# A change to a kernel

A Trainium2 kernel in Tile. Each change is traced through the code before it is run; then its result is given, and at the end why.

## The inputs

From the reference program:

~~~python
D_MODEL = 1024
BATCH = 1
SEQ = 128
DEPTH = 2
DEC_BATCH = 1
DEC_SEQ = 512
PAST_LEN = 128
GRID_W = 64
N_AB = (DEPTH + 1) // 2
N_C = DEPTH // 2
MLA_HEADS = 8
QK_NOPE_DIM = 64
QK_ROPE_DIM = 32
V_HEAD_DIM = 64
Q_LORA_RANK = 384
KV_LORA_RANK = 256
ROPE_BASE = 10000.0
ROPE_AXIS_DIM = QK_ROPE_DIM // 2
Q_BLOCK = 128
ATTN_SCALE = (QK_NOPE_DIM + QK_ROPE_DIM) ** -0.5
GMLP_GROUPS = 8
GMLP_CHUNK = 128
GMLP_WIDTH = D_MODEL // 2
GMLP_GROUP_DIM = GMLP_WIDTH // GMLP_GROUPS
QA_END = Q_LORA_RANK
KVA_END = QA_END + KV_LORA_RANK
KPE_END = KVA_END + QK_ROPE_DIM
IN_AB = KPE_END + 2 * GMLP_WIDTH
MIX_AB = MLA_HEADS * V_HEAD_DIM + GMLP_WIDTH
POOL_WINDOWS = (2, 4, 8, 16)
POOL_GROUP_DIM = D_MODEL // len(POOL_WINDOWS)
D_FF = 4 * D_MODEL
N_MOD = 6
EPS = 1e-6
kernel_name = 'hybrid_mla_gmlp_pool_diffusion_step'
_first_inputs = setup_inputs
_narrow_inputs = setup_inputs
~~~

The reference program's inputs, by name, type and shape:

~~~text
x_prompt: float32 [1, 128, 1024]
x_sample: float32 [1, 512, 1024]
cache_ckv: float32 [1, 1, 128, 256]
cache_kpe: float32 [1, 1, 128, 32]
c: float32 [1, 1024]
c_ctx: float32 [1024]
w_mod: float32 [2, 1024, 6144]
b_mod: float32 [2, 6144]
norm1_g: float32 [2, 1024]
norm2_g: float32 [2, 1024]
w_in_ab: float32 [1, 1024, 1696]
q_a_g: float32 [1, 384]
kv_a_g: float32 [1, 256]
w_q_b: float32 [1, 384, 768]
w_kv_b: float32 [1, 256, 1024]
gmlp_v_g: float32 [1, 512]
w_spatial: float32 [1, 8, 128, 128]
b_spatial: float32 [1, 8, 128]
w_out_ab: float32 [1, 1024, 1024]
w_pool: float32 [1, 4, 256, 256]
pool_scale: float32 [1, 1024]
w_ff1: float32 [2, 1024, 4096]
w_ff2: float32 [2, 4096, 1024]
final_g: float32 [1024]
~~~

## The kernel

This version passes the check below. Parts that the changes do not touch are left out, as marked.

~~~python
from contextlib import ExitStack
import numpy as np
import concourse.bass as bass
import concourse.tile as tile
from concourse import mybir
from concourse._compat import with_exitstack
from concourse.masks import make_identity
F32 = mybir.dt.float32
F32R = mybir.dt.float32r
AF = mybir.ActivationFunctionType
ALU = mybir.AluOpType
AX = mybir.AxisListType
PSUM = bass.MemoryType.PSUM
DRAM = bass.MemoryType.DRAM
D = 1024
KD = D // 128
NS, NP = 512, 128
T = NS + NP
NT = T // 128
NH = 8
NOPE, ROPE, VD = 64, 32, 64
RQ, RKV = 384, 256
GW = 512
FF = 4096
FB = 4
NFB = FF // (128 * FB)
PAST = 128
NKEY = PAST + T
EPS = 1e-6
SCALE = float((NOPE + ROPE) ** -0.5)
# ... lines 31 to 40 stand in the diff
KV_LAG = 1
KV_AT = {0: 0, 2: 3, 5: 6}
def segs(c):
    out = []
    if c[0] < NS:
        out.append((c[0], min(c[1], NS), 0))
    if c[1] > NS:
        out.append((max(c[0], NS), c[1], 1))
    return out
def run_gen(g):
    for _ in g:
        pass
class Background:
    def __init__(self):
        self.q = []
    def add(self, g):
        self.q.append(g)
    def step(self, n=1):
        while n > 0 and self.q:
            try:
                if next(self.q[0]) == "stop":
                    return
                n -= 1
            except StopIteration:
                self.q.pop(0)
    def drain(self):
        while self.q:
            self.step(1 << 30)
class Weights:
    def __init__(self, nc, raw):
        self.nc, self.raw = nc, raw
        self.items, self.loaded, self.done = [], 0, 0
        self.raw_live, self.raw_cap, self.tiles, self.live, self.cap = 0, RAWB, {}, 0, 0
        self.raws = {}
        self.slots = None
        self.caps = {}
        self.lo = nc.vector
        self.own = {}
# ... lines 79 to 81 left out
    def add(self, key, loads, size, use=None):
        self.items.append((key, loads, size, use))
    def loads(self):
        while self.loaded < len(self.items):
            key, loads, size, use = self.items[self.loaded]
            self.raw_cap = self.caps.get(key, self.raw_cap)
            if self.raw_live + len(loads) > self.raw_cap:
                return
            ts = []
            for src, shape in loads:
                t = self.raw.tile([128, 1024], F32, tag="raw", name="raw")
                n = int(np.prod(shape))
                v = t[:, 0:n]
                if len(shape) == 2:
                    v = v.rearrange("p (k n) -> p k n", k=shape[0])
                self.nc.sync.dma_start(out=v, in_=src)
                ts.append(t)
            self.raw_live += len(loads)
            self.raws[self.loaded] = ts
            self.loaded += 1
    def pump(self, n=1):
        if self.skip:
            self.skip = False
            return
        while n > 0 and self.done < len(self.items):
            key, loads, size, use = self.items[self.done]
            own = self.own.get(key)
            if use is None and own is None and self.live >= self.cap or key == self.hold:
                return
            self.loads()
            if self.done not in self.raws:
                return
            ts = self.raws.pop(self.done)
            if use is None:
                if own is None:
                    w = self.slots.tile([128, 2, 1024], F32R, tag="w", name="w")
                    self.live += 1
                else:
                    w = own()
                r = ts[0][:, 0:size]
                self.nc.scalar.activation(out=w[:, 0, 0:size], in_=r, func=AF.Copy)
                lo = self.nc.gpsimd if key[0] in self.slow else self.lo
                lo.tensor_tensor(
                    out=w[:, 1, 0:size], in0=r, in1=w[:, 0, 0:size].bitcast(F32), op=ALU.subtract
                )
                self.tiles[key] = w
                rest = None
            else:
                rest = use(ts)
            self.done += 1
            for f in self.later:
                f[0] -= 1
            self.flush(0)
            if rest:
                self.skip = False
                d = self.done
                self.pump()
                rest()
                self.skip = self.done > d
            self.used(len(loads))
            n -= 1
    def used(self, n):
        self.raw_live -= n
        self.loads()
    def flush(self, n=1 << 30):
        due = [f for f in self.later if f[0] <= n]
        self.later = [f for f in self.later if f[0] > n]
        for f in due:
            f[1]()
    def need(self, key):
        while key not in self.tiles:
            self.skip = False
            d = self.done
            self.pump(1)
            assert self.done > d, (key, self.items[self.done][0], self.live)
        return self.tiles[key]
    def free(self, key):
        del self.tiles[key]
        self.live -= key not in self.own
@with_exitstack
def body(ctx, tc, a):
    nc = tc.nc
    mm = nc.tensor.matmul
    act = nc.scalar.activation
    vec = nc.vector
    enter = ctx.enter_context
    enter(tc.manual_schedule())
    def pool(name, bufs, side=None, space=None):
# ... lines 170 to 172 left out
        if space is not None:
            kw["space"] = space
        s = ExitStack()
        p = s.enter_context(tc.tile_pool(name=name, bufs=bufs, **kw))
# ... lines 177 to 180 left out
    rawp, s_raw = pool("rawp", RAWB)
    sc, s_sc = pool("sc", 5)
    dr, s_dr = pool("dr", 1, space=DRAM)
    psa, s_psa = pool("psa", 1, space=PSUM)
    st = Weights(nc, rawp)
    bg = Background()
    def hl(hi, lo, src):
        act(out=hi, in_=src, func=AF.Copy)
        vec.tensor_tensor(out=lo, in0=src, in1=hi.bitcast(F32), op=ALU.subtract)
# ... lines 190 to 196 left out
    ones = const.tile([128, 1], F32, name="ones")
# ... lines 198 to 211 left out
    vec.tensor_scalar(out=sl, in0=sl, scalar1=1.0, scalar2=None, op0=ALU.add)
# ... lines 213 to 215 left out
    vec.tensor_tensor(out=cs[:, :, 0:2], in0=cvec, in1=sl, op=ALU.mult)
    modc = {}
# ... lines 218 to 235 left out
    def mod_end(l, g):
        ps = mod_ps.pop((l, g))
        row = sc.tile([128, 512], F32, tag="modrow", name="modrow", bufs=1)
# ... lines 239 to 254 left out
        modc[l, j] = m
# ... lines 256 to 273 left out
    mod0_row = sc.tile([128, 512], F32, tag="modrow", name="mod0_row", bufs=1)
# ... lines 275 to 281 left out
        ps = mod0_ps[:, half]
# ... lines 283 to 294 left out
    def mod0_cols(f, p):
        row = rows0.pop(f)
# ... lines 297 to 316 left out
    def vmod_use(l, j, k):
        def use(ts):
            if k == 0:
                mod_ps[l, j] = [rawp.tile([128, 1024], F32, tag="raw", name=f"acc{c}") for c in range(2)]
            acc, raw = mod_ps[l, j], ts[0]
# ... lines 322 to 334 left out
    def vmod_sum(l, j):
        acc = mod_ps.pop((l, j))
        ps = psa.tile([128, 512], F32, tag="mod", name="mod_ps")
# ... lines 338 to 342 left out
        row = sc.tile([128, 512], F32, tag="modrow", name="modrow", bufs=1)
        vec.tensor_copy(row, ps)
        mod_ps[l, j] = row
    def vmod_end(l, j):
        row = mod_ps.pop((l, j))
        pt = psa.tile([128, 4, 4, 32], F32, tag="mod", name="vmod_pt")
        for i in range(4):
            nc.tensor.transpose(pt[:, i, :, :].rearrange("p q n -> p (q n)"), row[:, tok(i)], ident)
        m = const.tile([128, 8, 2], F32, name=f"mod{l}{j}")
        for h in range(2):
            b = V["b_mod", l][:, 8 * j + 4 * h:8 * j + 4 * h + 4]
            vec.tensor_tensor(
                out=m[:, 4 * h:4 * h + 4, :], in0=pt[:, :, 2 * h:2 * h + 2, 0],
                in1=b.unsqueeze(2).to_broadcast([128, 4, 2]), op=ALU.add,
            )
        mod_done(l, j, m)
    def vmods(l):
        for j in range(6):
            for k in range(KD):
                w = a["w_mod"][l, k * 128:(k + 1) * 128, j * 1024:(j + 1) * 1024]
                yield ("mod", l, j, k), [(w, (1024,))], 0, vmod_use(l, j, k)
            yield None
    def tok(t):
        return slice(t * 128, (t + 1) * 128)
# ... lines 367 to 388 left out
    st.hold = ("mod", 0, 1, 0)
# ... lines 390 to 393 left out
    def add_w1(l, b):
        k = 0
        while k < KD:
            n = 1 if (l, b) == (0, 0) and k < 4 else 2
            W1.add(("w1", l, b, k))
            st.add(("w1", l, b, k), [(rows(a["w_ff1"][l], k, n, b * 512, 512), (n, 512))], n * 512)
            k += n
    def add_w2(l, b):
        for k in range(FB):
            r = (b * FB + k) * 128
            st.add(("w2", l, b, k), [(a["w_ff2"][l, r:r + 128, :], (1024,))], 1024)
    for l in range(2):
        add_w1(l, 0)
        vm = vmods(1)
        for b in range(1, NFB + 1):
# ... lines 409 to 412 left out
            if l == 0:
                ws, st.items[n0:] = st.items[n0:], []
                for i, w in enumerate(ws):
                    st.items.append(w)
                    v = next(vm, None) if VM_AT[0] <= 8 * b + i < VM_AT[1] else None
                    if v:
                        st.items.append(v)
                        st.caps.setdefault(v[0], RAWB - 2)
    def new_x():
        hs = [xp.tile([128, 4, T], F32, tag="X", name=f"x{i}") for i in range(2)]
# ... lines 423 to 430 left out
    tq = right.tile([128, 2, T], F32, name="tq")
    junk = tq.rearrange("p a t -> p (a t)")[:, 0:1024]
    xr = right.tile([128, KD, T], F32, tag="vn", name="xr")
# ... lines 434 to 443 left out
    st.loads()
    def rsqrt_cols(ss, n, dim, nm, scale=1.0):
        y, t, v = (sc.tile([128, 8], F32, tag="m", name=nm + i, bufs=10)[:, 0:n] for i in "ytv")
        vec.tensor_scalar(out=v, in0=ss, scalar1=1.0 / dim, scalar2=EPS, op0=ALU.mult, op1=ALU.add)
        act(out=y, in_=v, func=AF.Sqrt)
        vec.reciprocal(y, y)
        vec.tensor_tensor(out=t, in0=y, in1=v, op=ALU.mult)
        vec.scalar_tensor_tensor(out=t, in0=t, scalar=-0.5, in1=y, op0=ALU.mult, op1=ALU.mult)
        vec.scalar_tensor_tensor(out=y, in0=t, scalar=1.5, in1=y, op0=ALU.add, op1=ALU.mult)
        if scale != 1.0:
            vec.tensor_scalar(out=y, in0=y, scalar1=scale, scalar2=None, op0=ALU.mult)
        return y
    def subtiles(c):
        n = c[1] - c[0]
        out = [(o, 0) for o in range(0, n - 127, 128)]
        if n % 128:
            out.append((n - 128, 128 - n % 128))
        return out
    def spread(R, y, c):
        for j, (o, skip) in enumerate(subtiles(c)):
            mm(
# ... lines 465 to 467 left out
    class Norm:
        n_made = 0
        def __init__(self, x, c, eng=None):
            self.x, self.c, self.n = x, c, c[1] - c[0]
            self.eng = eng or nc.gpsimd
            self.wait, self.pairs = [], None
            Norm.n_made += 1
            self.seen, self.last = 0, []
            self.nm = f"nrm{Norm.n_made}"
            self.psum = lambda: psa.tile([128, 512], F32, tag="a", name="R_ps")
        def new(self, nm):
            return sc.tile([128, 332], F32, tag="n", name=nm)[:, 0:self.n]
        def square(self, k):
            if self.pairs is None:
                q = self.new("sq")
            else:
                if self.seen % 2 == 0:
                    self.pairs.append(new_hc("sq").bitcast(F32))
                q = self.pairs[-1][:, self.seen % 2, 0:self.n]
            act(out=q, in_=self.x[k][:, self.c[0]:self.c[1]], func=AF.Square)
            self.add()
# ... lines 489 to 495 stand in the diff
            else:
                self.last.append(q)
        def add(self):
            for q in self.wait:
                self.eng.tensor_tensor(out=self.acc, in0=self.acc, in1=q, op=ALU.add)
            self.wait = []
# ... lines 502 to 512 stand in the diff
            spread(self.R, y, self.c)
            yield
    def new_hc(nm):
        return hp.tile([128, 2, HW], F32R, tag="h", name=nm)
    def new_h(nm):
        return hp.tile([128, T], F32R, tag="h", name=nm)
    def norm_h(N, s, sh, H):
        x, c = N.x, N.c
        yield from N.rest()
        ts = []
        for k in range(KD + 1):
            if k < KD:
                t = N.new("ht")
                ts.append(t)
                H.append(new_hc(f"h{k}"))
                for c0, c1, m in segs(c):
                    v = slice(c0 - c[0], c1 - c[0])
                    vec.scalar_tensor_tensor(
                        out=t[:, v], in0=x[k][:, c0:c1], scalar=s[:, k, m:m + 1], in1=N.R[:, v],
                        op0=ALU.mult, op1=ALU.mult,
                    )
                    act(out=H[k][:, 0, v], in_=t[:, v], func=AF.Identity, bias=sh[:, k, m:m + 1])
            if k:
                for c0, c1, m in segs(c):
                    v = slice(c0 - c[0], c1 - c[0])
                    vec.scalar_tensor_tensor(
                        out=H[k - 1][:, 1, v], in0=ts[k - 1][:, v], scalar=sh[:, k - 1, m:m + 1],
                        in1=H[k - 1][:, 0, v].bitcast(F32), op0=ALU.add, op1=ALU.subtract,
                    )
                yield
    wk, s_wk = pool("wk0", 4, side="right")
    st.slow = SLOW
    st.slots, st.cap = wk, 4
    for k in range(2):
        st.own["wkv", k] = lambda k=k: wkv_t[k]
    C0 = ((0, 332), (332, T))
# ... lines 549 to 551 left out
    vec.tensor_scalar(out=b1, in0=V["b_mod", 0][:, 8:16], scalar1=1.0, scalar2=None, op0=ALU.add)
# ... lines 553 to 556 left out
    spread(misc[:, 0:NP], rx[:, 4:], (NS, T))
    H = [(new_h(f"hh{k}"), new_h(f"hl{k}")) for k in range(KD)]
    s, sh = modc[0, 1, "s"], modc[0, 0]
    def first_h(k):
        for c0, c1, m, R in ((0, NS, 0, Rx), (NS, T, 1, misc[:, 0:NP])):
            hi, lo = (t[:, c0:c1] for t in H[k])
            xv, b = xr[:, k, c0:c1], sh[:, k, m:m + 1]
            vec.scalar_tensor_tensor(
                out=xv, in0=x[k][:, c0:c1], scalar=s[:, k, m:m + 1], in1=R, op0=ALU.mult, op1=ALU.mult
# ... lines 566 to 570 left out
    def low(k, m):
        c0, c1 = (0, NS) if m == 0 else (NS, T)
        vec.scalar_tensor_tensor(
            out=H[k][1][:, c0:c1], in0=xr[:, k, c0:c1], scalar=sh[:, k, m:m + 1],
            in1=H[k][0][:, c0:c1].bitcast(F32), op0=ALU.add, op1=ALU.subtract,
        )
    def mm3(ps, st_, mv, first, last):
        mm(ps, lhsT=st_[0], rhs=mv[0], start=first, stop=False)
        mm(ps, lhsT=st_[0], rhs=mv[1], start=False, stop=False)
        mm(ps, lhsT=st_[1], rhs=mv[0], start=False, stop=last)
    def z_block(nm, items, n, pre=None):
        ps = [psp.tile([128, 512], F32, tag="z", name=f"{nm}_ps") for _ in range(NT)]
        for k0, nk in items:
            w = st.need((nm, k0))
            for k in range(k0, k0 + nk):
# ... lines 586 to 588 left out
                for t in range(NT):
                    mm3(
                        ps[t][:, 0:n],
                        (H[k][0][:, tok(t)], H[k][1][:, tok(t)]),
# ... lines 593 to 596 left out
                    if t == 2:
                        bg.step(2)
            st.free((nm, k0))
            if k0 != items[-1][0]:
                st.pump(2)
# ... lines 602 to 605 left out
    ps_kv = [psp.tile([128, 512], F32, tag="z", name="kv_ps") for _ in range(NT)]
    def kv_step(k):
# ... lines 608 to 611 left out
        for t in range(NT):
            mm3(
                ps_kv[t][:, 0:n],
                (H[k][0][:, tok(t)], H[k][1][:, tok(t)]),
# ... lines 616 to 619 left out
        if k == k0 + kv_k[k0] - 1:
            st.free(("kv", k0))
    st.pump(2)
    for f in range(KD + KV_LAG):
        if f < KD:
            if f < KD - 1:
                while f + 1 not in rows0:
                    st.pump()
# ... lines 628 to 631 left out
        if f + 1 in KV_AT:
            st.pump()
# ... lines 634 to 637 left out
    st.pump(2)
    kvt = right.tile([128, 6, RKV + 128], F32, tag="vn", name="kvt")
    nc.sync.dma_start(out=kvt[:, 0, 0:RKV], in_=a["cache_ckv"])
    xs = dr.tile([128, KD, T], F32, name="xs")
# ... lines 642 to 654 left out
    def kv_post():
        nc.sync.dma_start(out=a["new_kpe"], in_=kpe[:, NT, :])
        rot = sc.tile([128, 332], F32, tag="n", name="rot")[:, 0:256].rearrange("p (a t f) -> p a t f", a=2, t=4)
        vec.tensor_tensor(out=rot[:, 0], in0=kpe[:, 1:5, :], in1=kcs[:, 0], op=ALU.mult)
# ... lines 659 to 663 left out
        vec.tensor_tensor(out=kpe[:, 1:5, :], in0=rot[:, 0], in1=rot[:, 1], op=ALU.add)
# ... lines 665 to 711 left out
    bg.drain()
# ... lines 713 to 752 left out
    bg.drain()
# ... lines 754 to 759 left out
            junk = sc.tile([128, 512], F32, tag="modrow", name="junk5", bufs=1)
# ... lines 761 to 773 left out
    Q, last = [], []
    def late(*now):
        for lo, t, hi in last:
# ... lines 777 to 802 left out
    bg.drain()
# ... lines 804 to 814 left out
        vec.scalar_tensor_tensor(out=u, in0=p, scalar=V["b_s"][:, g:g + 1], in1=u, op0=ALU.add, op1=ALU.mult)
# ... lines 816 to 830 left out
    for hp_ in range(NH // 2):
        for c0 in (0, 384):
# ... lines 833 to 842 left out
            for e in range(2):
                r = slice(64 * e, 64 * e + 64)
                hi, lo = (t[r, 2 * hp_ + e, c0:c0 + 384] for t in kT)
# ... lines 846 to 865 left out
    at, s_at = pool("at", 1, side="right")
# ... lines 867 to 869 left out
    PTp = rawp.tile([128, 2, 128], F32, tag="raw", name="PTp")
    O, G = {}, {}
    cell = {}
# ... lines 873 to 879 left out
        ps = ps_s.tile([128, 2, 512], F32, tag="s", name="s_ps")
# ... lines 881 to 898 left out
        cell[i] = ps
# ... lines 900 to 903 left out
        ps = cell[i]
# ... lines 905 to 911 left out
        cell[i] = (v, m)
# ... lines 913 to 929 left out
        cell[i] = (P, m)
# ... lines 931 to 955 left out
    def transposes(i):
        kind, h, t = steps[i]
        todo = []
        if kind == "s":
            P = cell.pop(i)[0]
            part = PT[h % 2].rearrange("p t j n -> p (t j n)")
            for j in range(5):
# ... lines 963 to 966 left out
                if b % 4 == 3:
                    v = slice((b - 3) * 128, (b + 1) * 128)
                    todo.append((part[:, v], cell["pt"]))
            return todo
        pt = t_bank()
        if kind == "p":
            P = cell.pop(i)[0]
            for e in range(2):
                nc.tensor.transpose(pt[:, tok(e)], P[:, tok(e)], ident)
            todo.append((PTp, pt[:, 0:256].rearrange("p (j n) -> p j n", j=2)))
        else:
            G[h] = [new_hc(f"g{h}{ci}") for ci in range(2)]
# ... lines 979 to 983 left out
            for src, c0, c1 in ((pt, 0, 384), (p2, 384, T)):
                for ci, c in enumerate(C0):
                    a0, a1 = max(c0, c[0]), min(c1, c[1])
                    if a0 < a1:
                        hi, lo = (G[h][ci][:, i_, a0 - c[0]:a1 - c[0]] for i_ in range(2))
                        late.append((hi, lo, src[:, a0 - c0:a1 - c0]))
            cell["late"] = late
        return todo
    events = {}
    def pair(ps, n, j, p_, first, last):
        for e in range(2):
            rhs = PT[e][:, :, j, :] if n == NS else PTp[:, e, :]
            mm(
                ps[64 * e:64 * e + 64, 0:n], lhsT=vv[:, j, 2 * p_ + e, :], rhs=rhs,
                start=first, stop=last, tile_position=(0, 64 * e),
            )
    def heads_out(p_, ps, t0, n):
        o = out_tiles(p_)
        los = []
        for ci, c in enumerate(C0):
            a0, a1 = max(t0, c[0]), min(t0 + n, c[1])
            if a0 < a1:
                src = ps[:, a0 - t0:a1 - t0]
                hi, lo = (o[ci][:, j, a0 - c[0]:a1 - c[0]] for j in range(2))
                act(out=hi, in_=src, func=AF.Copy)
                los.append((hi, lo, src))
        return lows_of(los)
    def values(i, now):
        kind, h, t = steps[i]
        if kind == "s" and h % 2 and t == 3:
            ps = psa.tile([128, 512], F32, tag="a", name="o_ps")
            cell["o"] = ps
            for j in range(SPLIT):
                pair(ps, NS, j, h // 2, j == 0, False)
        elif kind == "p":
            ps = cell.pop("o")
            for j in range(SPLIT, 5):
                pair(ps, NS, j, h, False, j == 4)
            events.setdefault(now, []).append(lambda: heads_out(h, ps, 0, NS))
        elif kind == "g":
            ps = psa.tile([128, 512], F32, tag="mod" if h == NH // 2 - 1 else "a", name="op_ps")
            pair(ps, NP, 5, h, True, True)
            events.setdefault(now, []).append(lambda: heads_out(h, ps, NS, NP))
    def lows_of(todo):
        def f():
            for hi, lo, src in todo:
                vec.tensor_tensor(out=lo, in0=src, in1=hi.bitcast(F32), op=ALU.subtract)
        return f
    n_st = len(steps)
    st.raw_cap = RAWB - 1
    st.hold = "wo", 0
    LAG, turn = 3, [0]
    def copy(out, src):
        turn[0] += 1
        (vec.tensor_copy if turn[0] % 2 else nc.scalar.copy)(out, src)
    for i in range(n_st + LAG + 2):
# ... lines 1040 to 1042 left out
        if i % 3 != 2:
            st.pump()
# ... lines 1045 to 1052 left out
        for hi, lo, src in cell.pop("late", ()):
            act(out=hi, in_=src, func=AF.Copy)
            vec.tensor_tensor(out=lo, in0=src, in1=hi.bitcast(F32), op=ALU.subtract)
        for f in events.pop(i, ()) if i < n_st + LAG else ():
            f()()
        for n, (out, src) in enumerate(todo):
            copy(out, src)
# ... lines 1060 to 1069 left out
    st.slots, st.cap, st.hold, st.raw_cap = fw, 8, None, RAWB
    for k in range(4):
        st.own["w1", 0, 0, k] = lambda: fa.tile([128, 2, 512], F32R, tag="aa", name="w1h")
    for i in sorted(events):
        st.pump(2)
# ... lines 1075 to 1079 left out
    def residual(ps, d, c, gate, col=None):
        for c0, c1, m in segs(c):
            xv = x[d][:, c0:c1]
            p0 = col(c0) if col else c0 - c[0]
            vec.scalar_tensor_tensor(
                out=xv, in0=ps[:, p0:p0 + c1 - c0], scalar=gate[:, d, m:m + 1], in1=xv, op0=ALU.mult, op1=ALU.add
            )
    def bank(nm, n):
        return psm.tile([128, 512], F32, tag="m", name=nm)[:, 0:n]
    OG = [O[k] if k < 4 else G[k - 4] for k in range(8)]
    H = [[], []]
    for ci, c in enumerate(C0):
        n = c[1] - c[0]
        N = Norm(x, c)
        for d0, nd in ((0, 6), (6, 2)) if ci == 0 else ((d, 1) for d in range(KD)):
            pss = [bank("wo_ps", n) for _ in range(nd)]
            for j, k in enumerate(wo_k):
                w = st.need(("wo", k))
                for d in range(d0, d0 + nd):
                    mm3(
                        pss[d - d0],
                        (w[:, 0, tok(d)], w[:, 1, tok(d)]),
                        (OG[k][ci][:, 0, 0:n], OG[k][ci][:, 1, 0:n]),
                        j == 0,
                        j == 7,
                    )
                if d0 == KD - 1:
                    st.free(("wo", k))
                if ci and j % 4 == 1:
                    bg.step(3)
            for d in range(d0, d0 + nd):
                residual(pss[d - d0], d, c, modc[0, 2])
                N.square(d)
            if ci and d0 >= 3:
# ... lines 1114 to 1140 stand in the diff
            aa = A[b, f]
            r = fr.tile([128, 2, 352], F32, tag="r", name="r").rearrange("p a n -> p (a n)")
            for ci, ps in pss:
                c = C[ci]
                rv = r[:, c[0]:c[1]]
                act(out=rv, in_=ps, func=AF.Relu)
                vec.tensor_tensor(out=rv, in0=rv, in1=ps, op=ALU.mult)
            lo, hi = C[pss[0][0]][0], C[pss[-1][0]][1]
            act(out=aa[:, 0, lo:hi], in_=r[:, lo:hi], func=AF.Copy)
            vec.tensor_tensor(
                out=aa[:, 1, lo:hi], in0=r[:, lo:hi], in1=aa[:, 0, lo:hi].bitcast(F32), op=ALU.subtract
            )
        def down(b, d, c, ps=None, last=True):
            first = ps is None
            if first:
                ps = bank("dn_ps", c[1] - c[0])
            for k in range(FB):
                w = st.need(("w2", l, b, k))
                mm3(
                    ps,
                    (w[:, 0, tok(d)], w[:, 1, tok(d)]),
                    (A[b, k][:, 0, c[0]:c[1]], A[b, k][:, 1, c[0]:c[1]]),
                    first and k == 0,
                    last and k == FB - 1,
                )
            return ps
        def free1(b):
# ... lines 1168 to 1185 stand in the diff
        f2 = 0
        while f2 < NFB:
            if f1 < NFB and f1 < f2 + 2:
# ... lines 1189 to 1217 stand in the diff
                    st.pump()
                    for c in C:
                        residual(down(f2, d, c), d, c, modc[l, 5])
            else:
                for c in CL:
                    for d in range(KD):
                        st.pump()
                        residual(down(f2, d, c), d, c, modc[l, 5])
                        per_d(c, d)
                    per_c(c)
            for k in range(FB):
                st.free(("w2", l, f2, k))
            f2 += 1
    C1 = ((0, 324), (324, T))
    hg = {}
    PDs = {}
    cnt = const.tile([128, 4, 4, 8], F32, name="cnt")
    nc.gpsimd.dma_start(out=cnt, in_=a["cnt"])
# ... lines 1236 to 1241 stand in the diff
        return c0 - (C0[0][1] - HALO) + (0 if c0 < NS else PAD)
    def pool_h(ci):
        N = norms[C0[ci]]
        c, s, sh = N.c, modc[1, 1, "s"], modc[1, 0]
        yield from N.rest()
        for g in G_ORDER:
            for k in (2 * g, 2 * g + 1):
                t = N.new("pt")
                vec.tensor_tensor(out=t, in0=x[k][:, c[0]:c[1]], in1=N.R, op=ALU.mult)
                for c0, c1, m in segs(c):
                    v = slice(c0 - c[0], c1 - c[0])
                    p0 = pcol(ci, c0)
                    act(
                        out=hg[ci, g][:, k % 2, p0:p0 + c1 - c0], in_=t[:, v], func=AF.Identity,
# ... lines 1256 to 1268 stand in the diff
        j0 = pcol(ci, c[0]) - W // 2
        L = pcol(ci, c[1] - 1) + W // 2 - j0
        cur, w, i = hg[ci, g][:, :, j0:j0 + L], 1, 0
        if eng is nc.gpsimd:
            if ci:
                own = [rawp.tile([128, 1024], F32, tag="raw", name=f"win{j}") for j in range(2)]
                own = [t[:, 0:2 * HW].rearrange("p (k n) -> p k n", k=2) for t in own]
            else:
                own = [new_hc(f"win{j}").bitcast(F32) for j in range(2)]
        while w < W:
            L -= w
            if eng is nc.gpsimd:
                nxt = own[i % 2][:, :, 0:L]
            else:
                nxt = fr.tile([128, 2, 352], F32, tag="r", name="win")[:, :, 0:L]
            eng.tensor_tensor(out=nxt, in0=cur[:, :, 0:L], in1=cur[:, :, w:w + L], op=ALU.add)
            cur, w, i = nxt, 2 * w, i + 1
            yield
        cell["win", g] = cur
    def pool_diff(ci, g):
        c = C1[ci]
        W = 2 << g
        src = cell.pop(("win", g)) if g else None
        p0 = pcol(ci, c[0])
        L = pcol(ci, c[1] - 1) + 1 - p0
        hv = hg[ci, g][:, :, p0:p0 + L]
        dif = new_hc(f"dif{g}").bitcast(F32)[:, :, 0:L]
        PDs[ci, g] = dif
        ends = [at_ for at_ in (0, NS) if c[0] <= at_ < c[1]]
        if g == 0:
            prev = hg[ci, g][:, :, p0 - 1:p0 - 1 + L]
            vec.tensor_tensor(out=dif, in0=prev, in1=hv, op=ALU.subtract)
            for at_ in ends:
                v = pcol(ci, at_) - p0
                nc.gpsimd.memset(dif[:, :, v:v + 1], 0.0)
            yield
            return
        vec.scalar_tensor_tensor(out=dif, in0=src, scalar=1.0 / W, in1=hv, op0=ALU.mult, op1=ALU.subtract)
        for e, n, at_ in ((0, 1, 0), (1, 2, NS - PAD), (3, 1, T - PAD)):
            if c[0] <= at_ < c[1]:
                v0 = pcol(ci, at_) - p0
                d_, s_, h_ = (
                    t[:, :, v0:v0 + 2 * PAD * n].rearrange("p k (e m) -> p k e m", e=n)[:, :, :, 0:PAD]
                    for t in (dif, src, hv)
                ) if n > 1 else (t[:, :, v0:v0 + PAD].unsqueeze(2) for t in (dif, src, hv))
                cb = cnt[:, g, e:e + n, :].unsqueeze(1).to_broadcast([128, 2, n, PAD])
                vec.tensor_tensor(out=d_, in0=s_, in1=cb, op=ALU.mult)
                vec.tensor_tensor(out=d_, in0=d_, in1=h_, op=ALU.subtract)
        yield
    def pool_vec(ci):
        hgen = pool_h(ci)
        for _ in range(5):
            yield next(hgen)
        run_gen(windows(ci, 3, nc.gpsimd))
        yield from hgen
        for g in G_ORDER[1:]:
            if g:
                yield from windows(ci, g, vec)
            yield from pool_diff(ci, g)
        yield from pool_diff(ci, 3)
    def final_tile(t, fg):
        y = rawp.tile([128, D], F32, tag="raw", name="y")
        ss = sc.tile([128, 8], F32, tag="m", name="ssy", bufs=10)
        ps = []
        for q in range(2):
            p = bank("y_ps", 512)
            ps.append(p)
# ... lines 1336 to 1338 left out
        yield
        vec.tensor_tensor(out=ss[:, 2:3], in0=ss[:, 0:1], in1=ss[:, 1:2], op=ALU.add)
        r = rsqrt_cols(ss[:, 2:3], 1, D, f"ry{t}")
        yield
        for q in range(2):
            v = slice(512 * q, 512 * q + 512)
            vec.scalar_tensor_tensor(out=y[:, v], in0=ps[q], scalar=r, in1=fg[:, v], op0=ALU.mult, op1=ALU.mult)
        nc.sync.dma_start(out=a["y"][tok(t), :], in_=y)
        yield
    def final(c):
        if c[0] == 0:
            fg = rawp.tile([128, D], F32, tag="raw", name="fg")
            nc.sync.dma_start(out=fg, in_=a["final_g"].to_broadcast([128, D]))
            cell["fg"] = fg
        for t in range(c[0] // 128, c[1] // 128):
            bg.add(final_tile(t, cell["fg"]))
        if c[1] == T:
            bg.drain()
    def pool_mm(ci, N):
        c = C1[ci]
        p0 = pcol(ci, c[0])
        L = pcol(ci, c[1] - 1) + 1 - p0
        for g in G_ORDER[1:] + G_ORDER[:1]:
            for m in range(2):
                ps = bank("pool_ps", L)
                for k in range(2):
                    mm(
                        ps, lhsT=wp[g][:, k, tok(m)], rhs=PDs[ci, g][:, k, :],
                        start=(k == 0), stop=(k == 1),
# ... lines 1368 to 1373 stand in the diff
        src = a["w_pool"].rearrange("g (k p) n -> p g k n", p=128)
        for g in G_ORDER[1:] + G_ORDER[:1]:
# ... lines 1376 to 1384 stand in the diff
            if c == C0[1]:
                norms[c].pairs = []
# ... lines 1387 to 1396 stand in the diff
            for g in G_ORDER:
                hg[0, g] = new_hc(f"hg{g}").bitcast(F32)
# ... lines 1399 to 1439 stand in the diff
    return np.ascontiguousarray(v.reshape(-1, 128).T)
def _tables():
    f = np.float32
    t = np.arange(NS)
    inv = (f(10000.0) ** (-np.arange(0, 16, 2, dtype=f) / f(16))).astype(f)
    ang = np.stack([(t // 64).astype(f)[:, None] * inv, (t % 64).astype(f)[:, None] * inv], axis=1)
    cos, sin = np.cos(ang).astype(f), np.sin(ang).astype(f)
    c = np.stack([cos, cos], axis=2).reshape(NS, ROPE)
    s = np.stack([-sin, sin], axis=2).reshape(NS, ROPE)
    kcs = np.stack([c, s]).reshape(2, NS // 128, 128, ROPE).transpose(2, 0, 1, 3)
    tq = np.ones((128, 2, T), f)
    for par, (pe, sw) in enumerate(((64, 96), (0, 32))):
        tq[pe:pe + 32, par, 0:NS] = c.T
        tq[sw:sw + 32, par, 0:NS] = s.T
        tq[sw:sw + 32, par, NS:T] = 0.0
    cnt = np.zeros((4, 4, 8), f)
    for g, w in enumerate((2, 4, 8, 16)):
        for e, n in ((0, NS), (2, NP)):
            tt = np.arange(n)
            k = np.clip(tt + w // 2, 0, n) - np.clip(tt - w // 2, 0, n)
            cnt[g, e] = f(1) / k[:8].astype(f)
            cnt[g, e + 1] = f(1) / k[-8:].astype(f)
    cnt = np.broadcast_to(cnt, (128, 4, 4, 8))
    return np.ascontiguousarray(kcs), tq, np.ascontiguousarray(cnt)
def kernel(**inputs):
    import concourse.bacc as _bacc
    from concourse.bass_utils import run_bass_kernel_spmd as _run
    i = {k: np.asarray(v) for k, v in inputs.items()}
    kcs, tq, cnt = _tables()
    w_q = i["w_q_b"][0].reshape(RQ, NH, NOPE + ROPE)
    nope, pe = w_q[..., :NOPE], w_q[..., NOPE:]
    sw = pe.reshape(RQ, NH, 2, 2, 8)[:, :, :, ::-1].reshape(RQ, NH, ROPE)
    even = np.concatenate([nope, pe, sw], axis=-1)
    odd = np.concatenate([pe, sw, nope], axis=-1)
    w_qx = np.stack([even[:, 0::2], odd[:, 1::2]], axis=2).reshape(RQ, NH * 128)
    w_kv = i["w_kv_b"][0].reshape(RKV, NH, 2, 64).transpose(0, 2, 1, 3).reshape(RKV, 1024)
    vecs = []
    for l in range(2):
        vecs += [_cols(i["b_mod"][l]), _cols(i["norm1_g"][l]), _cols(i["norm2_g"][l])]
    vecs += [_cols(i["pool_scale"][0]), _cols(i["q_a_g"][0]), i["b_spatial"][0].T]
    arrays = {
# ... lines 1481 to 1500 left out
        "cnt": cnt,
    }
    outs = {"y": (T, D), "new_ckv": (NP, RKV), "new_kpe": (NP, ROPE)}
# ... lines 1504 to 1520 left out
~~~

## The check

Each version is built for the chip and then run in the instruction-level simulator with its race detector on. The run must end, and the outputs must be finite and agree with the reference within bounds. A version can fail by a data race, a semaphore race, a deadlock, NaN or inf, wrong values, a read of memory that it has not written, or a refusal by the build. The simulator fills memory that was never written with NaN and refuses most reads of bytes that still belong to an earlier tile. Tile gives a tile its slot at its first write; tiles of one tag take their slots in the order in which the code first writes them, while other ready work may be reordered; a deadlock over slots is found when the kernel is built.

## Change 1, to the kernel above

~~~diff
--- before.py
+++ after.py
@@ -31,10 +31,14 @@
 PAD = 8
 HW = 340
 RAWB = 5
-POOL_AT = 5
+POOL_AT = 6
 MID_AT = 5
+WIDE = 4
+NLAST = 2
+STEPS = (4,) * 8
+TURNS = '11w', '', '1w', '0w11', '0w11', '0110', '011', '011', '01', '1', '1', '1', '1', '111', '111', '', ''
 VM_LAG = 3, 4
-AHEAD = 4
+AHEAD = (4, 4), (1, 1, 1, 1, 1, 1, 2)
 SPLIT = 3
 SLOW = "ws", "wkv"
 VM_AT = 11, 64
@@ -489,7 +493,7 @@
             self.seen += 1
             if self.seen == 1:
                 self.acc = q
-            elif self.seen < KD - 1:
+            elif self.seen <= KD - NLAST:
                 self.wait.append(q)
                 if self.eng is nc.gpsimd:
                     self.add()
@@ -502,11 +506,12 @@
         def rest(self):
             sub = subtiles(self.c)
             yield "stop"
+            self.add()
             ps = self.psum()
             cols = ps[:, 400:400 + len(sub)]
             for j, (o, _) in enumerate(sub):
                 for i, q in enumerate([self.acc] + self.last):
-                    mm(cols[:, j:j + 1], lhsT=q[:, o:o + 128], rhs=ones, start=(i == 0), stop=(i == 2))
+                    mm(cols[:, j:j + 1], lhsT=q[:, o:o + 128], rhs=ones, start=(i == 0), stop=(i == len(self.last)))
             y = rsqrt_cols(cols, len(sub), D, self.nm)
             self.R = ps[:, 0:self.n]
             yield "stop"
@@ -1114,27 +1119,25 @@
                 st.pump()
         bg.add(norm_h(N, modc[0, 4, "s"], modc[0, 3], H[ci]))
         bg.step()
-    def mlp(l, C, H, lead, CL, per_d, per_c, mid, tick=None):
+    def mlp(l, C, H, lead, CL, per_d, per_c, mid, tick=None, turn=None):
         A = {}
-        def up(b, f, ci, tick=None):
+        def up(b, fs, ci, tick=None):
             n = C[ci][1] - C[ci][0]
-            ps = bank("up_ps", n)
+            pss = [bank("up_ps", n) for _ in fs]
             for k in range(KD):
-                if k == 4 and tick:
-                    tick()
-                key = ("w1", l, b, k)
-                o = f * 128
+                if tick:
+                    tick(k)
+                key, o = ("w1", l, b, k), 0
                 if key not in W1:
-                    key, o = ("w1", l, b, k - 1), o + 512
+                    key, o = ("w1", l, b, k - 1), 512
                 w = st.need(key)
-                mm3(
-                    ps,
-                    (w[:, 0, o:o + 128], w[:, 1, o:o + 128]),
-                    (H[ci][k][:, 0, 0:n], H[ci][k][:, 1, 0:n]),
-                    k == 0,
-                    k == KD - 1,
-                )
-            return ps
+                for f, ps in zip(fs, pss):
+                    v = slice(o + f * 128, o + f * 128 + 128)
+                    mm3(
+                        ps, (w[:, 0, v], w[:, 1, v]), (H[ci][k][:, 0, 0:n], H[ci][k][:, 1, 0:n]),
+                        k == 0, k == KD - 1,
+                    )
+            return pss
         def square_relu(b, f, pss):
             if (b, f) not in A:
                 A[b, f] = fa.tile([128, 2, T], F32R, tag="aa", name="aa")
@@ -1168,18 +1171,32 @@
             for k in range(KD):
                 if ("w1", l, b, k) in W1:
                     st.free(("w1", l, b, k))
+        def lead_tick(ci, k):
+            if turn and ci == 0:
+                turn(TURNS[k + 1])
+            else:
+                bg.step(STEPS[k])
         while not H[0]:
             bg.step()
         for ci in range(2):
-            for i in range(lead):
-                ps = up(i // FB, i % FB, ci, lambda: bg.step(3))
-                bg.step(4)
-                square_relu(i // FB, i % FB, [(ci, ps)])
-                if mid and not ci:
-                    mid(i)
-                if ci and i % FB == FB - 1:
-                    free1(i // FB)
-                st.pump()
+            i = 0
+            while i < lead:
+                n = WIDE if i == 0 else 1
+                b, fs = i // FB, [(i + j) % FB for j in range(n)]
+                pss = up(b, fs, ci, (lambda k: lead_tick(ci, k)) if n > 1 else lambda k: bg.step(3 * (k == 4 and not (turn and ci == 0))))
+                for j in range(n):
+                    if turn and ci == 0:
+                        turn(TURNS[9 + i + j])
+                    else:
+                        bg.step(4)
+                    square_relu(b, fs[j], [(ci, pss[j])])
+                    if mid and not ci:
+                        mid(i + j)
+                    if not (turn and n > 1 and ci == 0):
+                        st.pump()
+                i += n
+                if ci and i % FB == 0:
+                    free1(b)
             if ci == 0:
                 bg.drain()
         f1 = lead // FB
@@ -1189,29 +1206,32 @@
                 for f in range(FB):
                     pss = []
                     for ci in range(2):
-                        pss.append((ci, up(f1, f, ci)))
+                        pss.append((ci, up(f1, [f], ci)[0]))
                         st.pump()
                     square_relu(f1, f, pss)
                 free1(f1)
                 f1 += 1
                 continue
             if tick and f2 == NFB - 2:
-                for c in C:
-                    n = AHEAD if c is C[0] else 1
-                    for d0 in range(0, KD, n):
+                for c, sizes in zip(C, AHEAD):
+                    d0 = 0
+                    for n in sizes:
                         pss = []
                         for d in range(d0, d0 + n):
                             pss.append(down(f2, d, c, None, False))
-                            if n > 1:
+                            if c is C[0]:
                                 st.pump()
-                        tick(c)
+                        if c is C[1] and d0 + n == KD:
+                            for k in range(FB):
+                                st.free(("w2", l, f2, k))
+                        tick(c, d0)
                         for d in range(d0, d0 + n):
                             residual(down(f2 + 1, d, c, pss[d - d0]), d, c, modc[l, 5])
                             per_d(c, d)
+                        d0 += n
                     per_c(c)
-                for b in (f2, f2 + 1):
-                    for k in range(FB):
-                        st.free(("w2", l, b, k))
+                for k in range(FB):
+                    st.free(("w2", l, f2 + 1, k))
                 return
             if f2 < NFB - 1:
                 for d in range(KD):
@@ -1236,6 +1256,10 @@
     norms = {}
     G_ORDER = (3, 2, 1, 0)
     HALO = 16
+    H1 = [[], []]
+    def later_h(i):
+        yield from norm_h(N[i], modc[1, 4, "s"], modc[1, 3], H1[i])
+    g0 = later_h(0)
     def pcol(ci, c0):
         if ci == 0:
             return c0 + PAD
@@ -1256,13 +1280,18 @@
                         scale=s[:, k, m:m + 1], bias=sh[:, k, m:m + 1],
                     )
                 yield
+    def keep():
+        n = C0[0][1]
+        row = sc.tile([128, 512], F32, tag="modrow", name="halo", bufs=1)
+        cell["halo"] = row[:, 0:8 * HALO].rearrange("p (g k n) -> p g k n", g=4, k=2)
+        for g in G_ORDER:
+            nc.gpsimd.tensor_copy(cell["halo"][:, g], hg[0, g][:, :, pcol(0, n - HALO):pcol(0, n)])
     def next_h():
-        n = C0[0][1]
         for g in G_ORDER:
             hg[1, g] = fa.tile([128, 2, 352], F32, tag="aa", name=f"hh{g}")
             for z0 in (pcol(1, NS - 1) + 1, pcol(1, T - 1) + 1):
                 nc.gpsimd.memset(hg[1, g][:, :, z0:z0 + PAD], 0.0)
-            nc.gpsimd.tensor_copy(hg[1, g][:, :, 0:HALO], hg[0, g][:, :, pcol(0, n - HALO):pcol(0, n)])
+            nc.gpsimd.tensor_copy(hg[1, g][:, :, 0:HALO], cell["halo"][:, g])
     def windows(ci, g, eng):
         c = C1[ci]
         W = 2 << g
@@ -1368,6 +1397,8 @@
                     )
                 residual(ps, 2 * g + m, c, modc[1, 2, "p"], lambda c0: pcol(ci, c0) - p0)
                 N.square(2 * g + m)
+                if ci == 0 and m:
+                    st.pump()
     N = {}
     wp = {}
     def load_wp():
@@ -1376,9 +1407,21 @@
             wp[g] = new_hc(f"wp{g}").bitcast(F32).rearrange("p a n -> p (a n)")[:, 0:512]
             wp[g] = wp[g].rearrange("p (k n) -> p k n", k=2)
             nc.sync.dma_start(out=wp[g], in_=src[:, g])
-    def tick0(c):
-        if c == C0[1]:
+    def tick0(c, d):
+        if c == C0[0]:
+            return
+        if d != POOL_AT:
             bg.step(3)
+            return
+        bg.drain()
+        st.flush()
+        keep()
+        st.lo = nc.gpsimd
+        st.caps["w1", 1, 0, 0] = RAWB
+        N[0] = Norm(x, C1[0], vec)
+        pool_mm(0, N[0])
+        bg.add(g0)
+        bg.step()
     def per_d0(c, d):
         if d == 0:
             norms[c] = Norm(x, c)
@@ -1387,10 +1430,8 @@
         norms[c].square(d)
         if c == C0[1]:
             bg.step(3)
-            if d == POOL_AT:
-                bg.drain()
-                N[0] = Norm(x, C1[0], vec)
-                pool_mm(0, N[0])
+            if d >= POOL_AT:
+                st.pump()
     def per_c0(c):
         if c == C0[0]:
             load_wp()
@@ -1399,41 +1440,30 @@
                 nc.gpsimd.memset(hg[0, g][:, :, 0:PAD], 0.0)
             bg.add(pool_vec(0))
     mlp(0, C0, H, FB, C0, per_d0, per_c0, None, tick0)
-    H = [[], []]
+    H = H1
     N[1] = Norm(x, C1[1], vec)
     norms[C0[1]].psum = lambda: bank("R_ps", 512)
-    g0, g1 = norm_h(N[0], modc[1, 4, "s"], modc[1, 3], H[0]), pool_vec(1)
-    def go(g, n=1):
-        for _ in range(n):
-            next(g)
-    st.flush()
+    next_h()
+    g1 = pool_vec(1)
     st.raw_cap = RAWB
     st.caps["w1", 1, 1, 2] = RAWB - 2
-    go(g0, 2)
-    next_h()
-    st.pump(2)
-    go(g0, 3)
-    go(g1, 2)
-    go(g0)
-    st.pump(2)
-    go(g0)
-    go(g1)
-    st.lo = nc.gpsimd
-    for _ in range(4):
-        go(g0)
-        st.pump()
-    st.lo = vec
-    run_gen(g0)
-    bg.add(g1)
+    def turn1(what):
+        for t in what:
+            if t in "01":
+                next((g0, g1)[int(t)], None)
+            else:
+                st.lo = nc.gpsimd if t == "w" else vec
+                st.pump()
+                st.lo = vec
+    turn1(TURNS[0])
     def mid1(i):
-        if i == 3:
-            bg.drain()
+        if i == MID_AT:
+            turn1("1" * 30)
             st.raw_cap = RAWB
             st.loads()
-        if i == MID_AT:
             pool_mm(1, N[1])
             bg.add(norm_h(N[1], modc[1, 4, "s"], modc[1, 3], H[1]))
-    mlp(1, C1, H, 2 * FB, ((0, 384), (384, T)), lambda c, d: bg.step(2), lambda c: final(c), mid1)
+    mlp(1, C1, H, 2 * FB, ((0, 384), (384, T)), lambda c, d: bg.step(2), lambda c: final(c), mid1, None, turn1)
     for s_ in (s_psm, s_fw, s_fa, s_fr, s_psa, s_dr, s_sc, s_raw, s_xp, s_hp, s_const):
         s_.close()
 def _cols(v):
~~~

### Trace

1. The hunks in order.
 - Constants: `POOL_AT` 6, `WIDE` 4, `NLAST`, `STEPS`, `TURNS`, `AHEAD` as two size lists.
 - `Norm.square`/`rest`: test `self.seen <= KD - NLAST`, an extra `self.add()`, stop at `len(self.last)`.
 - `mlp.up`: takes a list `fs`, one "m" bank per entry, tick called on every k.
 - Lead loop: four features at once, `turn` drives ci 0.
 - Last two blocks: `AHEAD` sizes, w2 of `f2` freed before the last tick.
 - `H1`, `later_h`, `g0` made early.
 - `keep` copies halos into an sc "modrow" tile; `next_h` reads that.
 - `pool_mm`: `st.pump()` when `ci == 0 and m`.
 - `tick0`/`per_d0`: pool_mm(0), `st.flush()`, `caps["w1", 1, 0, 0]`, g0 started at d0 = 6.
 - Tail: `turn1` replaces the hand-made order; g1 is run by `TURNS`; `mid1` acts at i = 5.

2. Norm counts. KD − NLAST = 6, so seen 2..6 go to `wait` and 7, 8 to `last`, as `seen < KD - 1` gave. The stop index is 2 again. `square` calls `self.add()` before appending, so the extra add finds an empty list. Closed.

3. Does `up` read an H tile before its low half exists in layer 1? tick(6) steps g0 to its first "stop", d = 6 to the second, d = 7 three yields: spread, then lows of k = 0 and 1. Before k = 2, `'0w11'` gives low 2; k = 3 low 3; k = 4 `'0110'` lows 4 and 5; k = 5 low 6; k = 6 low 7. Each is emitted before its matmul. Closed.

4. Banks. Four up banks plus g1's `R_ps` make five. `pss = [bank("wo_ps", n) for _ in range(nd)]` with nd = 6 already holds six of tag "m" at once. At the d0 = 6 tick two pss are held while pool_mm takes one at a time. Closed.

5. Halo. `bg.drain()` ends pool_vec(0), so hg[0] is written before `keep` copies it on GpSimd, SBUF to SBUF. By then the last vmod row of the one-slot "modrow" tag has been retired. `next_h` reads `cell["halo"]` after that. Columns 0:128 hold 4·2·16 values. The pool_mm(0) residual touches x columns 0:324, g1 reads 332 on. Closed.

6. Frees. `free(("w2", l, f2, k))` follows `down(f2, ...)` for d = 6 and 7 of C[1], and only block 7 is used later. `free1(b)`: lead 4 gives i = 4, block 0; lead 8 gives i = 4 and 8, blocks 0 and 1. Each fires after its last matmul. Closed.

7. Raw slots. `rawp` has RAWB = 5 slots of tag "raw". g1's `windows(1, 3, nc.gpsimd)` takes two: `own = [rawp.tile([128, 1024], F32, tag="raw", name=f"win{j}") for j in range(2)]`. What leaves two slots free for them? Only `st.caps["w1", 1, 1, 2] = RAWB - 2`, which `loads` consults only at the moment `self.loaded` points to that key.

8. Name the layer-1 items i0..i3 = w1(1,0,·) and i4.. = w1(1,1,·). The lead needs all eight w1 tiles live under cap 8 before any `free1`, so w1(1,1) cannot be interleaved with w2: i4..i7 are w1(1,1,0/2/4/6), and i5 is the capped key. The lines adding these items are left out, but this bound fixes their order.

9. State before the d0 = 6 tick of C[1]. The last vmod item (j 5, k 7) sits behind w2(0,6,3), and its cap entry left raw_cap at 3. All of w2(0,7) was pumped in C[0]'s pass, because `down(f2 + 1, ...)` needs it. Each `used` refilled raws up to 3, so i0, i1, i2 are already loaded. Weights live are w2(0,6) and w2(0,7) = 8 = cap, so nothing beyond is pumped.

10. The tick. Four w2(0,6) tiles are freed: live 4. `st.caps["w1", 1, 0, 0] = RAWB` comes after i0 was loaded, so raw_cap stays 3. pool_mm(0) pumps four times: i0 → load i3, i1 → i4, i2 → i5, i3 → i6. i5 is loaded here, while its cap entry does not yet exist. Had the cap of 5 taken hold, the pointer would have run even further. The pumps at d = 6 and 7 return because live is 8.

11. After `mlp(0)`: w2(0,7) freed, live 4, raws i4, i5, i6. Now `st.raw_cap = RAWB` and only then `st.caps["w1", 1, 1, 2] = RAWB - 2`. The pointer stands at i7; the key is never met again and the cap remains 5.

12. The turns. g1 yields: stop, stop, spread, group 3, group 2; its sixth `next` runs the window. Ones: `TURNS[0]` 2, `[2]` 3, `[3]` 5, `[4]` sixth. The "w" before it: one in each of `[0]`, `[2]`, `[3]`, `[4]`.
 - First w: loads i7, i8 (raw_live 5), converts i4, loads i9.
 - Second: i5, loads i10. Third: i6, loads i11. Fourth: i7, loads i12.
 Weights live: i0..i7 = 8. Raw live: i8..i12 = 5, all slots.

13. The sixth `next` then writes win0. Can a raw slot come free for it? i8..i12 are released only by `pump`, which returns while `self.live >= self.cap` (8 ≥ 8). The first `free1` of layer 1 is in ci = 1 at i = 4. Those matmuls read H[1], which `norm_h(N[1], ...)` makes after pool_mm(1), whose `PDs[1, 3]` reads the window. So win0 waits for raw i8, i8 for a w slot, the w slot for ci = 1's matmuls, those for H[1], and H[1] for win0. Tile gives slots in order of first write, and i8..i12's loads come earlier in the code, so reordering does not help.

14. Would the previous order have met the cap? There i0..i2 were loaded when the cap entry was set, then i3, i4 followed and i5 dropped the cap to 3. Two slots stayed for the windows, so the count agrees with the passing code.

15. Remaining: "aa" tiles. g1 has read the last hg by its sixteenth `next`, at `TURNS[10]`; A tiles of the first block follow from the fifteenth on, and by then several hg tiles are released. No fault shows there.

16. Weighing: the early pumps in pool_mm(0) carry the loader past the key whose cap reserves two raw slots. The resulting slot cycle does not depend on timing, and the build should report it before any value is computed. A deadlock is forecast; the doubt is a cap entry in a left-out line.

Verdict before the run: it deadlocks (chance of passing: 12 in 100).

### Result

The version deadlocked.

~~~text
DeadlockException: Deadlock detected!
Tile win0_8112 (needed by I-8114, InstTensorTensor from kernel.py::1313) is waiting for a slot of tag 'raw' of pool 'rawp' (bufs=5); all of that tag's slots are held by raw_8029, raw_8034, raw_8058, raw_8080, raw_8110.
If the tiles on a line above must be live at the same time, raise bufs= for their tag or give some of them another tag.
  line 1541, in kernel: with tile.TileContext(nc) as tc:
~~~

## Trying a fix

Steps 10 to 13 found this fault. In the message, `win0_8112` waits while `raw_8029` to `raw_8110` hold all five slots of `rawp`. The reservation must apply wherever the loader stands, so the tail has to set `raw_cap` to `RAWB - 2` directly instead of through a key already passed.

~~~diff
--- before.py
+++ after.py
@@ -1446,6 +1446,5 @@
     next_h()
     g1 = pool_vec(1)
-    st.raw_cap = RAWB
-    st.caps["w1", 1, 1, 2] = RAWB - 2
+    st.raw_cap = RAWB - 2
     def turn1(what):
         for t in what:
~~~

From three loaded raws, each of the four "w" pumps releases one and loads one. Three raws and two windows fill five slots without a cycle. Had five been loaded at the tail, the four pumps would still leave three. `mid1` restores `RAWB` after g1 is exhausted. The first A tiles meet at most four hg tiles. The main doubt is a second slot cycle in tags "h" or "aa", whose counts are not printed, or a race that the deadlock hid. Chance of passing: 77 in 100.

The patched version passed the check.

The run confirms that three raws and two windows fit, and that no second fault of tags "h" or "aa" stops this version; it was not run on a chip. The patch cures the fault for the check and gives up only load look-ahead until `mid1`. "has to set `raw_cap`" is too strong: window buffers from `new_hc` are another possible place to mend; the slot count of tag "h" is not printed.

## Why change 1 failed

The rule that decides the case comes from `loads` and `pump`: a cap entry takes effect only when `self.loaded` points at its key, and the raw of a layer-1 weight is released only by its conversion, which stops once `self.live >= self.cap`. Before the change only three layer-1 items were loaded when the entry was set, so the loader still met the key and the cap fell to 3 in time.

On a chip. The build stops while the instructions are being ordered, so no program exists and nothing reaches a chip.

The trace in hindsight. Steps 10 to 13 decided it, and their counts hold. Two statements are false by the printed code, though neither touches the cycle. Step 12 misnames g1's yields: the `yield` in `pool_h` stands inside `for k in (2 * g, 2 * g + 1)`, so the fourth and fifth yields are the two halves of group 3, not groups 3 and 2; the sixth `next` still runs the window. Step 15 miscounts: g1 last reads an hg tile, in `pool_diff(ci, 3)`, at its twentieth `next`, in `TURNS[13]`, not at its sixteenth in `TURNS[10]`. After the fifteenth only the hg tile of group 2 has had its last read, so "several" is false at the first A tile as well. Step 8 inferred the item order, since some of the adding lines are left out. The failing build left steps 2, 3, 5 and the conclusion of step 15 untested; the patched version keeps those lines and passed, which agrees with their conclusions but tests none of them alone.

To carry over. When a change moves prefetch calls earlier, check whether the loader has already passed the key whose cap entry reserves slots, and count the shared tag's holders at the reserved tile's first write.
